# A change to a kernel

A Trainium2 kernel in Tile for eight cores. Each change is traced through the code before it is run; then its result is given, and at the end why.

## The inputs

From the reference program:

~~~python
D_MODEL = 1024
BATCH = 1
SEQ = 1024
DEPTH = 2
GRID_W = 64
CTX_LEN = 256
N_MIXERS = 2
D_RNN = 1024
RG_HEADS = 8
RG_BLOCK = D_RNN // RG_HEADS
RG_CONV = 4
RG_C = 8.0
POOL_WINDOWS = (2, 4, 8, 16)
N_POOL_GROUPS = len(POOL_WINDOWS)
POOL_GROUP = D_MODEL // N_POOL_GROUPS
D_FF = 3 * D_MODEL
FFN_CONV = 3
N_MOD = 6
N_RG_LAYERS = (DEPTH + 1) // 2
N_POOL_LAYERS = DEPTH // 2
EPS = 1e-6
kernel_name = "hybrid_rglru_pool_dit_trunk"
_drawn_inputs = setup_float32
def setup_float32(seed: int = 0) -> dict:
    key = jax.random.key(0)
    ks = iter(jax.random.split(key, 32))
    f32 = jnp.float32
    def nrm(shape, scale):
        return jax.random.normal(next(ks), shape, f32) * scale
    a0 = jax.random.uniform(next(ks), (N_RG_LAYERS, 2, D_RNN), f32, 0.9, 0.999)
    return {
        "x": nrm((BATCH, SEQ, D_MODEL), 1.0),
        "c": nrm((BATCH, D_MODEL), 1.0),
        "ctx": nrm((BATCH, CTX_LEN, D_MODEL), 1.0),
        "c_ctx": nrm((D_MODEL,), 1.0),
        "ada_w": nrm((DEPTH, D_MODEL, N_MOD * D_MODEL), 0.5 * D_MODEL ** -0.5),
        "ada_b": nrm((DEPTH, N_MOD * D_MODEL), 0.01),
        "norm_pre_mix": 1.0 + nrm((DEPTH, D_MODEL), 0.05),
        "norm_post_mix": 1.0 + nrm((DEPTH, D_MODEL), 0.05),
        "norm_pre_ffn": 1.0 + nrm((DEPTH, D_MODEL), 0.05),
        "norm_post_ffn": 1.0 + nrm((DEPTH, D_MODEL), 0.05),
        "rg_w_in": nrm((N_RG_LAYERS, D_MODEL, 2 * D_RNN), D_MODEL ** -0.5),
        "rg_conv_w": nrm((N_RG_LAYERS, RG_CONV, D_RNN), RG_CONV ** -0.5),
        "rg_conv_b": nrm((N_RG_LAYERS, D_RNN), 0.01),
        "rg_gate_a_w": nrm((N_RG_LAYERS, 2, RG_HEADS, RG_BLOCK, RG_BLOCK), RG_BLOCK ** -0.5),
        "rg_gate_a_b": nrm((N_RG_LAYERS, 2, D_RNN), 0.01),
        "rg_gate_x_w": nrm((N_RG_LAYERS, 2, RG_HEADS, RG_BLOCK, RG_BLOCK), RG_BLOCK ** -0.5),
        "rg_gate_x_b": nrm((N_RG_LAYERS, 2, D_RNN), 0.01),
        "rg_lambda": jnp.log(a0) - jnp.log1p(-a0),
        "rg_w_out": nrm((N_RG_LAYERS, D_RNN, D_MODEL), D_RNN ** -0.5),
        "pool_w": nrm((N_POOL_LAYERS, N_POOL_GROUPS, POOL_GROUP, POOL_GROUP), POOL_GROUP ** -0.5),
        "pool_b": nrm((N_POOL_LAYERS, D_MODEL), 0.01),
        "pool_scale": 1.0 + nrm((N_POOL_LAYERS, D_MODEL), 0.1),
        "ffn_w_up": nrm((DEPTH, D_MODEL, 2 * D_FF), D_MODEL ** -0.5),
        "ffn_conv_w": nrm((DEPTH, FFN_CONV, D_FF), FFN_CONV ** -0.5),
        "ffn_conv_b": nrm((DEPTH, D_FF), 0.01),
        "ffn_w_down": nrm((DEPTH, D_FF, D_MODEL), D_FF ** -0.5),
    }
def setup_float32(seed=0):
    import zlib
    import numpy as np
    out = dict(_drawn_inputs(seed))
    spreads = {}
    factors = {'ctx': 4.244,
     'norm_post_mix': 2.679,
     'norm_post_ffn': 2.917,
     'rg_conv_b': 6.093,
     'rg_gate_a_b': 39.289,
     'rg_gate_x_b': 23.543,
     'pool_b': 8.0,
     'ffn_conv_b': 8.0}
    for name, (base, spread) in spreads.items():
        noise = np.random.default_rng([zlib.crc32(name.encode()), seed]).standard_normal(out[name].shape)
        drawn = base * np.exp(spread * noise) if base else spread * noise
        out[name] = __import__('jax').numpy.asarray(drawn.astype(out[name].dtype))
    for name, factor in factors.items():
        out[name] = (out[name] * factor).astype(out[name].dtype)
    return out
def setup_inputs():
    return {k: jnp.asarray(v).astype(jnp.bfloat16) for k, v in setup_float32(0).items()}
~~~

## The kernel

This version passes the check below. Parts that the changes do not touch are left out, as marked.

~~~python
import numpy as np
import concourse.bass as bass
import concourse.tile as tile
from concourse import mybir
from concourse.libnrt import PhysicalAddress, get_dma_mask_from_physical, logical_to_physical_core_id
F32 = mybir.dt.float32
BF = mybir.dt.bfloat16
A = mybir.ActivationFunctionType
OP = mybir.AluOpType
ET = mybir.EngineType
GROUPS = [list(range(8))]
EPS = 1e-6
LNEXP = "natural_log_exp_and_others"
S8 = ("core_a", "core_b", "hbm")
CUT = ((0, 24), (24, 72), (72, 128))
WINDOWS = (2, 4, 8, 16)
PIECE = ((0, 80), (80, 128))
LEAD = 128 - CUT[1][1] - 2
RUN = LEAD + CUT[0][1] - 1
def input_shard_spec():
    return {
        "x": (None, S8, None),
# ... lines 23 to 40 left out
        def band(n):
            t = np.arange(n)
            lo, hi = np.clip(t - w // 2, 0, n), np.clip(t + w // 2, 0, n)
            s = np.arange(n)[:, None]
            return ((s >= lo[None]) & (s < hi[None])).astype(np.float32), (hi - lo).astype(np.float32)
# ... lines 46 to 57 left out
    ins = {k: t[tuple(slice(None) for _ in t.shape)] for k, t in ins.items()}
# ... lines 59 to 68 left out
def body(tc, nc, ins, out, tabs, pid, P):
    v, act, pe, gp, sp = nc.vector, nc.scalar, nc.tensor, nc.gpsimd, nc.sync
    def after(d, on):
        tc.add_manual_dep(
            d.ins, on.ins.name,
            mybir.DependencyInfo(mybir.DependencyClass.Sync, mybir.DependencyReason.DATA),
            reason="order")
        return d
    def pt(shape, dt, name, **kw):
        return P.tile(shape, dt, name=name, **kw)
    class Exchange:
        def __init__(self, outs_):
            self.outs = outs_
            self.cm = tc.collective(replica_groups=GROUPS, shared_outs=outs_, sems=len(outs_))
        def __enter__(self):
            self.cc = self.cm.__enter__()
            return self
        def __exit__(self, *a):
            return self.cm.__exit__(*a)
        def send(self, i, mine, **kw):
            n = self.cc.remote_dma_broadcast_einops(self.outs[i], mine, remote_sem=self.cc.sems[i], **kw)
            self.cc.wait_inc(self.cc.sems[i], n, acquire=[self.outs[i]])
    GATHER = dict(repeat="R p f -> S p R f")
# ... lines 92 to 110 left out
    def carve(o, shape):
        n = int(np.prod(shape[1:]))
        t = arenaC[:, o:o + n]
        return t.rearrange("p (k n) -> p k n", k=shape[1]) if len(shape) == 3 else t
    winr = carve(0, [128, 8, 128])
    wing = carve(1024, [128, 8, 128])
    wlr = carve(2048, [128, 8, 128])
    wlg = carve(3072, [128, 8, 128])
    wc = carve(4096, [128, 8, 128])
    gw = pt([128, 4, 128], BF, "gw")
    gp.dma_start(out=ra_[16:112, :], in_=ins["ada_b"].rearrange("l (a b) -> (l a) b", b=128))
    gp.dma_start(out=ra_[0:16, :], in_=ins["norm_pre_mix"].rearrange("l (a b) -> (l a) b", b=128))
    sp.dma_start(out=x_in[:], in_=ins["x"][0])
    sp.dma_start(out=r0[0:1, :], in_=ins["c"])
    sp.dma_start(out=r0[1:2, :], in_=ins["c_ctx"].rearrange("(a b) -> a b", a=1))
    sp.dma_start(out=adaA, in_=ins["ada_w"][0, :, 0:2048])
    sp.dma_start(out=winr, in_=wiv[:, :, bass.ds(pid * 128 + 1024, 128)])
    sp.dma_start(out=ctx_in, in_=ins["ctx"][0])
# ... lines 129 to 134 left out
        sp.dma_start(out=rs_[o:o + n, :], in_=src)
    gp.memset(ident[:], 0.0)
    gp.affine_select(out=ident[:], in_=ident[:], compare_op=OP.not_equal, fill=1.0, base=0,
                     pattern=[[-1, 128]], channel_multiplier=1)
# ... lines 139 to 146 left out
    parS = pt([128, 11], F32, "parS")
# ... lines 148 to 152 left out
    xT = [pt([128, 8, b - a], BF, f"xT{c}") for c, (a, b) in enumerate(CUT)]
    xall = [pt([128, 8, 8, b - a], BF, f"xall{c}", tag=f"xall{c}") for c, (a, b) in enumerate(CUT)]
    resT = pt([128, 8, 128], BF, "resT")
    x1T = pt([128, 8, 128], BF, "x1T")
    x1 = pt([128, 1024], BF, "x1")
    x2 = None
# ... lines 159 to 163 left out
    mod1 = pt([128, 48], F32, "mod1")
    def small(name, n=1, p=128):
        return pt([p, n], F32, name)
    def by_core(t, c):
        return t.rearrange("p (r t) -> p r t", r=8)[:, :, CUT[c][0]:CUT[c][1]]
    def cols(ps, c):
        return ps[:, 0:8 * (CUT[c][1] - CUT[c][0])]
    def cols_r(ps, c):
        return cols(ps, c).rearrange("p (r i) -> p r i", r=8)
    def halves(t):
        return [t[:, 0:512], t[:, 512:1024]]
    def adab(l, o, n):
        return parA[:, 16 + 48 * l + o:16 + 48 * l + o + n]
    def mcols(l, j):
        return mod0[:, 8 * j:8 * j + 8, 0] if l == 0 else mod1[:, 8 * j:8 * j + 8]
    def pool_rstd(parts, n, name):
        m = small(name + "_m", p=n)
        v.tensor_scalar(m[:], parts[0], parts[1], EPS, OP.add, OP.add)
        r = small(name + "_r", p=n)
        gp.tensor_tensor(r[:], m[:], mhalf[0:n, :], OP.pow)
        return r
    def prefetch(func):
        act.activation(junk[:], epsc[:], func)
    def warm(n, ps, on=None):
        for i in range(n):
            m = pe.matmul(ps[:, 0:512], lhsT=ones_s[:], rhs=wz[:], start=True, stop=True)
            if i == 0 and on is not None:
                after(m, on)
    def make_row(name, gate, gain, eng):
        gc = small(name + "_c", 8)
        eng.tensor_tensor(gc[:], gate, gain, OP.mult)
        hi = pt([128, 8], BF, name + "_hi")
        eng.tensor_copy(hi[:], gc[:])
        lo = small(name + "_lo", 8)
        eng.tensor_tensor(lo[:], gc[:], hi[:], OP.subtract)
        d = pt([128, 2, 8, 128], BF, name + "_d", tag="rowdiag")
        for i, t in enumerate((hi, lo)):
            eng.tensor_tensor(d[:, i], ident[:].unsqueeze(1).to_broadcast([128, 8, 128]),
                              t[:].unsqueeze(2).to_broadcast([128, 8, 128]), OP.mult)
        row = pt([128, 1024], F32, name)
        ps = {}
        def spread(h, ps_of):
            ps[h] = ps_of(f"{name}_p{h}")
            for i in range(2):
                pe.matmul(ps[h][:], lhsT=ones_s[:], rhs=d[:, i, 4 * h:4 * h + 4, :], start=(i == 0), stop=(i == 1))
        def finish(h):
            act.copy(row[:, 512 * h:512 * h + 512], ps[h][:])
        return row, spread, finish
    def load_up(l, gate):
        wv = ins["ffn_w_up"][l].rearrange("(k p) n -> p k n", p=128)
        for j in range(2):
            for q in range(2):
                d = sp.dma_start(out=wup[l][:, 4 * q:4 * q + 4, 384 * j:384 * j + 384],
                                 in_=wv[:, 4 * q:4 * q + 4, bass.ds(pid * 384 + 3072 * j, 384)])
                after(d, gate)
    def down_pieces(l):
# ... lines 220 to 222 left out
        def load(n, gate):
            for _ in range(min(n, len(todo))):
                m, q = todo.pop(0)
                after(sp.dma_start(out=ts[m][:, 2 * q:2 * q + 2, :], in_=wv[m][:, 2 * q:2 * q + 2, :]), gate)
        return ts, load
    def shift_col(l):
        sh = pt([128, 8], BF, f"shf{l}")
        gp.tensor_copy(sh[:], mcols(l, 3))
        return sh
    def up_bias(l, sh, ps):
        for m in range(6):
            for k in range(8):
                pe.matmul(ps[:, m:m + 1], lhsT=wup[l][:, k, 128 * m:128 * m + 128], rhs=sh[:, k:k + 1],
                          start=(k == 0), stop=(k == 7))
        b = small(f"upb{l}", 6)
        return b, lambda eng: (eng.copy if eng is act else eng.tensor_copy)(b[:], ps[:, 0:6])
    def up_fold(l):
        af = small(f"af{l}", 8)
        v.scalar_tensor_tensor(af[:], mcols(l, 4), 1.0, parB[:, 16 + 8 * l:24 + 8 * l], OP.add, OP.mult)
        def fold(ks, eng):
            for k in ks:
                w = wup[l][:, k, :]
                if eng is act:
                    act.activation(w, w, A.Copy, scale=af[:, k:k + 1])
                else:
                    v.tensor_scalar(w, w, af[:, k:k + 1], None, OP.mult)
        return fold
    with tc.sbuf_pool(name="rg", bufs=1) as B, tc.psum_pool(name="smps", bufs=2) as SM:
        def bt(shape, dt, name, **kw):
            return B.tile(shape, dt, name=name, **kw)
        def sm(shape, dt, name):
            return SM.tile(shape, dt, name=name, tag="sm")
        flat = lambda t: t[:].rearrange("p r k i -> p r (k i)")
        gA = bt([128, 8, 32], F32, "gA")
        call = bt([128, 8, 8, 32], BF, "call")
        ex = Exchange([gA[:]] + [flat(xall[c]) for c in range(3)] + [flat(call)])
        ex.__enter__()
        p0 = sm([128, 2], BF, "p0")
        pe.transpose(p0[:], r0[:], ident[0:2, 0:2])
        th0 = bt([128, 2], F32, "th0")
        s0 = [small(f"x0s{h}") for h in range(2)]
        act.activation(sq[:], x_in[:, 0:512], A.Square, scale=1.0 / 32.0, accum_out=s0[0][:])
        sqd = bt([128, 512], BF, "sqd")
        v.scalar_tensor_tensor(sqd[:], x_in[:, 512:1024], 1.0 / 1024.0, x_in[:, 512:1024], OP.mult, OP.mult,
                               accum_out=s0[1][:])
        act.activation(th0[:], p0[:], A.Tanh, scale=0.5)
        prefetch(A.Softplus)
        rx = pool_rstd([s0[0][:], s0[1][:]], 128, "x0")
        th1 = bt([128, 2], F32, "th1")
        v.tensor_scalar(th1[:], th0[:], 0.5, 0.5, OP.mult, OP.add)
        v.tensor_tensor(sil[:], th1[:], p0[:], OP.mult)
        zpool = tc.psum_pool(name="zps", bufs=1)
        Z = zpool.__enter__()
        def zt(name, n=512):
            return Z.tile([128, 512], F32, name=name)[:, 0:n]
        for h in range(2):
            v.tensor_scalar(halves(xhat)[h], halves(x_in)[h], rx[:], None, OP.mult)
        wps = zt("wps")
        warm(3, wps)
        mps = sm([128, 16, 2], F32, "mpsA")
        for i in range(16):
            pe.matmul(mps[:, i, :], lhsT=adaA[:, 128 * i:128 * i + 128], rhs=sil[:], start=True, stop=True)
        mA = bt([128, 32], F32, "mA")
        v.tensor_copy(mA[:], mps[:].rearrange("p i s -> p (i s)"))
        xp = sm([128, 8, 128], BF, "xp")
        for fb in range(8):
            pe.transpose(xp[:, fb, :], xhat[:, 128 * fb:128 * fb + 128], ident[:])
        for c in (0, 2, 1):
            v.tensor_copy(xT[c][:], xp[:, :, slice(*CUT[c])])
        for c in (None, 0, 2, 1):
            if c is None:
                ex.send(0, mA[:], **GATHER)
                continue
            ex.send(1 + c, xT[c][:].rearrange("p k i -> p (k i)"), **GATHER)
        sc0 = [small(f"c0s{h}", p=32) for h in range(2)]
        for h in range(2):
            act.activation((sq, sqb)[h][0:32, :], ctx_in[:, 512 * h:512 * h + 512], A.Square, scale=1.0 / 32.0,
                           accum_out=sc0[h][:])
        p1 = sm([128, 112], BF, "p1")
        pe.transpose(p1[:], ra_[:], ident[0:112, 0:112])
        warm(2, wps)
        p1s = sm([128, 11], BF, "p1s")
        pe.transpose(p1s[:], rs_[:], ident[0:11, 0:11])
        warm(3, wps)
        rl = bt([128, 9 * 128 + 4], BF, "rl")
        rc = bt([128, 259], BF, "rc")
        mAs = bt([128, 32], F32, "mAs")
        v.reduce_sum(mAs[:], gA[:].rearrange("p r f -> p f r"), axis=mybir.AxisListType.X)
        v.tensor_copy(parA[:], p1[:])
        v.tensor_tensor(mod0[:, 0:16, :], mAs[:].rearrange("p (i s) -> p i s", s=2),
                        adab(0, 0, 16).unsqueeze(2).to_broadcast([128, 16, 2]), OP.add)
        acol = bt([128, 2, 8], F32, "acol")
        shb = bt([128, 2, 8], BF, "shb")
        v.scalar_tensor_tensor(acol[:, 0], mod0[:, 8:16, 0], 1.0, parA[:, 0:8], OP.add, OP.mult)
        for s in range(2):
            gp.tensor_copy(shb[:, s], mod0[:, 0:8, s])
        rcx = pool_rstd([sc0[0][:], sc0[1][:]], 32, "c0")
        for k in range(8):
            if k < 7:
                v.tensor_scalar(wlr[:, k, :], winr[:, k, :], acol[:, 0, k:k + 1], None, OP.mult)
            else:
                act.activation(wlr[:, k, :], winr[:, k, :], A.Copy, scale=acol[:, 0, k:k + 1])
        chat = arenaC[0:32, 5120:6144]
        act.activation(chat, ctx_in[:], A.Copy, scale=rcx[:])
        v.scalar_tensor_tensor(acol[:, 1], mod0[:, 8:16, 1], 1.0, parA[:, 0:8], OP.add, OP.mult)
        cps = sm([128, 8, 32], BF, "cps")
        cT = bt([128, 8, 32], BF, "cT")
        rec = {c: zt(f"rec{c}") for c in (0, 2, 1)}
        rlv = rl[:, LEAD + 2:LEAD + 1026]
        pb = sm([128, 4], F32, "pb")
        zb = bt([128, 4], F32, "zb")
        def z_mm(c):
            for k in range(8):
                z = pe.matmul(cols(rec[c], c), lhsT=wlr[:, k, :], rhs=xall[c][:, :, k, :],
                              start=(k == 0), stop=(k == 7))
            return z
        def z_out(c):
            act.activation(by_core(rlv, c), cols_r(rec[c], c), A.Identity, bias=zb[:, 0:1])
        for s in range(2):
            for k in range(8):
                pe.matmul(pb[:, s:s + 1], lhsT=winr[:, k, :], rhs=shb[:, s, k:k + 1], start=(k == 0), stop=(k == 7))
        v.tensor_copy(zb[:, 0:2], pb[:, 0:2])
        z = z_mm(0)
        for fb in range(8):
            pe.transpose(cps[:, fb, :], chat[:, 128 * fb:128 * fb + 128], ident[0:32, 0:32])
        for k in range(8):
            v.tensor_scalar(wc[:, k, :], winr[:, k, :], acol[:, 1, k:k + 1], None, OP.mult)
        v.tensor_copy(cT[:], cps[:])
        v.tensor_copy(parS[:], p1s[:])
        hb = bt([128, 4], F32, "hb")
        v.tensor_scalar(hb[:], parS[:, 5:9], 0.5, None, OP.mult)
        dg = bt([128, 4, 128], BF, "dg")
        for k in range(4):
            v.tensor_scalar(dg[:, k, :], ident[:], parS[:, k:k + 1], None, OP.mult)
        for t, a, b, n in ((rl, LEAD + 2, LEAD + 1026, 9 * 128 + 4), (rc, 2, 258, 259)):
            v.memset(t[:, 0:a], 0.0)
            v.memset(t[:, b:n], 0.0)
        cl = bt([128, 2], F32, "cl")
        cln = bt([128, 2], F32, "cln")
        ex.send(4, cT[:].rearrange("p k i -> p (k i)"), **GATHER)
        for d in range(2):
            for j, key in enumerate(("rg_gate_a_w", "rg_gate_x_w")):
                after(sp.dma_start(out=gw[:, 2 * d + j, :], in_=ins[key][0, d, 0]), z)
        z = z_mm(2)
        ex.__exit__(None, None, None)
        z_out(0)
        spl = bt([128, 2], F32, "spl")
        act.activation(spl[:], parS[:, 9:11], A.Softplus, scale=-1.0)
        prefetch(A.Tanh)
        z_out(2)
        after(sp.dma_start(out=wing, in_=wiv[:, :, bass.ds(pid * 128, 128)]), z)
        after(sp.dma_start(out=adaB, in_=ins["ada_w"][0, :, 2048:6144]), z)
        for o, n, src in (
                (0, 16, ins["norm_post_mix"].rearrange("l (a b) -> (l a) b", b=128)),
                (16, 16, ins["norm_pre_ffn"].rearrange("l (a b) -> (l a) b", b=128)),
                (32, 16, ins["norm_post_ffn"].rearrange("l (a b) -> (l a) b", b=128)),
                (48, 18, ins["ffn_conv_w"].rearrange("l k (m b) -> (l k m) b", b=128)),
                (66, 6, ins["ffn_conv_b"].rearrange("l (m b) -> (l m) b", b=128))):
            after(sp.dma_start(out=rb_[o:o + n, :], in_=src), z)
        load_up(0, z)
        ub = bt([128, 1536], BF, "ub")
        cb = parS[:, 4:5]
        def runs(t, at, last):
            w = t[:, at:at + 9 * 128].rearrange("p (j i) -> p j i", i=128)
            return w[:, 0:8, RUN:128] if last else w[:, :, 0:RUN]
        UB = 256 - LEAD
        sa = [bt([128, 1280], BF, f"sa{k}", tag=tg)[:, 0:5 * RUN].rearrange("p (j i) -> p j i", i=RUN)
              for k, tg in enumerate(("w0", "m0", "w1", "m1"))]
        VJ = 5
        def tap(k):
            return runs(rl, k, False)[:, 0:VJ]
        act.activation(sa[1], tap(1), A.Identity, scale=parS[:, 1:2], bias=cb)
        v.tensor_scalar(sa[0], tap(0), parS[:, 0:1], None, OP.mult)
        v.scalar_tensor_tensor(sa[2], tap(2), parS[:, 2:3], sa[0], OP.mult, OP.add)
        v.scalar_tensor_tensor(sa[3], tap(3), parS[:, 3:4], sa[2], OP.mult, OP.add)
        v.tensor_tensor(runs(ub, UB, False)[:, 0:VJ], sa[1], sa[3], OP.add)
        v.tensor_scalar(cl[:], spl[:], 4.0, None, OP.mult)
        v.tensor_scalar(cln[:], spl[:], -4.0, None, OP.mult)
        z_mm(1)
        cva = zt("cva", (9 - VJ) * RUN).rearrange("p (j i) -> p j i", i=RUN)
        for k in range(4):
            pe.matmul(cva, lhsT=dg[:, k, :], rhs=runs(rl, k, False)[:, VJ:9], start=(k == 0), stop=(k == 3))
        z_out(1)
        act.activation(runs(ub, UB, False)[:, VJ:9], cva, A.Identity, bias=cb)
        cvl = sm([128, 8, 128 - RUN], F32, "cvl")
        for k in range(4):
            pe.matmul(cvl[:], lhsT=dg[:, k, :], rhs=runs(rl, k, True), start=(k == 0), stop=(k == 3))
        v.tensor_scalar(runs(ub, UB, True), cvl[:], cb, None, OP.add)
        zpool.__exit__(None, None, None)
        gpool = tc.psum_pool(name="rgps", bufs=2, reuse_waits="tile")
        PS = gpool.__enter__()
        def gate_tile(d, which):
            return PS.tile([128, 1536], F32, name=f"gt{d}{which}", tag="big")
        def gate_runs(ps, d, last):
            o, i = runs(ps, 256 - 256 * d, last), runs(ub, UB, last)
            n = 8 if last else 9
            edges = [e for e in ((0, 2, 6, n) if d == 0 else (0, 4, 8, 9)) if e <= n]
            for a, b in zip(edges, edges[1:]):
                pe.matmul(o[:, a:b], lhsT=gw[:, 2 * d, :], rhs=i[:, a:b], start=True, stop=True)
        def gate_mm(d, which):
            ps = gate_tile(d, which)
            base = 0 if d == 0 else 256
            cuts = (LEAD, 512, 1024, LEAD + 1280)
            for a, b in zip(cuts, cuts[1:]):
                pe.matmul(ps[:, a:b], lhsT=gw[:, 2 * d + which, :], rhs=ub[:, base + a - LEAD:base + b - LEAD],
                          start=True, stop=True)
            return ps
        def gate_act(ps, d, which):
            th = bt([128, 1280], BF, f"th{d}{which}", tag=f"thi{d}")
            act.activation(th[:], ps[:, LEAD:LEAD + 1280], A.Tanh, scale=0.5, bias=hb[:, 2 * which + d:2 * which + d + 1])
            return th
        thf = [bt([128, 1408], F32, f"th{d}0", tag=f"thr{d}") for d in range(2)]
        def th_part(d, part):
            if part is None:
                at = LEAD + 1024 * d
                o, i = thf[d][:, at:at + 256], gtc[:, d]
            else:
                o, i = (runs(t, 256 - 256 * d, part) for t in (thf[d], gt[d]))
            act.activation(o, i, A.Tanh, scale=0.5, bias=hb[:, d:d + 1])
        gt = [gate_tile(d, 0) for d in range(2)]
        for d in range(2):
            gate_runs(gt[d], d, False)
            th_part(d, False)
        for d in range(2):
            gate_runs(gt[d], d, True)
            th_part(d, True)
        rec3 = sm([128, 256], F32, "rec3")
        for k in range(8):
            pe.matmul(rec3[:], lhsT=wc[:, k, :], rhs=call[:, :, k, :], start=(k == 0), stop=(k == 7))
        v.tensor_scalar(rc[:, 2:258], rec3[:], zb[:, 1:2], None, OP.add)
        cvc = sm([128, 256], F32, "cvc")
        for k in range(4):
            pe.matmul(cvc[:], lhsT=dg[:, k, :], rhs=rc[:, k:k + 256], start=(k == 0), stop=(k == 3))
        v.tensor_scalar(ub[:, 0:256], cvc[:], cb, None, OP.add)
        gp.tensor_copy(ub[:, 1280:1536], ub[:, 0:256])
        gtc = sm([128, 2, 256], F32, "gtc")
        for d in range(2):
            pe.matmul(gtc[:, d], lhsT=gw[:, 2 * d, :], rhs=ub[:, 0:256], start=True, stop=True)
        for d in range(2):
            th_part(d, None)
        def exp_a(d, thr):
            a = bt([128, 1280], F32, f"a{d}")
            act.activation(a[:], thr, A.Exp, scale=cln[:, d:d + 1], bias=cln[:, d:d + 1])
            return a
        def tanh_t(d, thr):
            t = bt([128, 1280], BF, f"t{d}")
            act.activation(t[:], thr, A.Tanh, scale=cl[:, d:d + 1], bias=cl[:, d:d + 1])
            return t
        def w_of(d, thi):
            w = bt([128, 1280], BF, f"w{d}", tag=f"w{d}")
            v.scalar_tensor_tensor(w[:], thi[:], 1.0, ub[:, 256 * d:256 * d + 1280], OP.add, OP.mult)
            return w
        def q_of(d, a, eng):
            q = bt([128, 1280], BF, f"q{d}")
            eng.tensor_tensor(q[:], a[:], a[:], OP.mult)
            return q
        def v_of(d, q, t):
            v.scalar_tensor_tensor(t[:], q[:], 1.0, t[:], OP.add, OP.mult)
            return t
        thr0, thr1 = (t[:, LEAD:LEAD + 1280] for t in thf)
# ... lines 483 to 490 left out
        for k in range(8):
            v.tensor_scalar(wlg[:, k, :], wing[:, k, :], acol[:, 0, k:k + 1], None, OP.mult)
        q0 = q_of(0, a0, v)
        q1 = q_of(1, a1, gp)
        w0 = w_of(0, thi0)
        v0 = v_of(0, q0, t0)
        w1 = w_of(1, thi1)
        v1 = v_of(1, q1, t1)
        pbg = sm([128, 1], F32, "pbg")
        for k in range(8):
            pe.matmul(pbg[:], lhsT=wing[:, k, :], rhs=shb[:, 0, k:k + 1], start=(k == 0), stop=(k == 7))
        v.tensor_copy(zb[:, 2:3], pbg[:])
        mB = bt([128, 32], F32, "mB")
        mpsB = sm([128, 32], F32, "mpsB")
        for i in range(32):
            zB = pe.matmul(mpsB[:, i:i + 1], lhsT=adaB[:, 128 * i:128 * i + 128], rhs=sil[:, 0:1], start=True, stop=True)
        v.tensor_copy(zb[:, 2:3], pbg[:])
        gB = bt([128, 8, 32], F32, "gB")
        gM1 = bt([128, 8, 48], F32, "gM1")
        ex = Exchange([gB[:], gM1[:], gya[0][:], gya[1][:]])
        ex.__enter__()
        act.copy(mB[:], mpsB[:])
        ex.send(0, mB[:], **GATHER)
        wov = ins["rg_w_out"][0].rearrange("(k p) n -> p k n", p=128)
        for q in range(2):
            after(sp.dma_start(out=ada1[:, 3072 * q:3072 * q + 3072], in_=ins["ada_w"][1, :, 3072 * q:3072 * q + 3072]), zB)
        gpt = PS.tile([128, 1536], F32, name="gps", tag="big")
        gps = [gpt[:, 512 * c:512 * c + 512] for c in range(3)]
        for c in range(3):
            for k in range(8):
                zg = pe.matmul(cols(gps[c], c), lhsT=wlg[:, k, :], rhs=xall[c][:, :, k, :], start=(k == 0), stop=(k == 7))
        for q in range(4):
            after(sp.dma_start(out=w_out[:, 2 * q:2 * q + 2, :], in_=wov[:, 2 * q:2 * q + 2, :]), zg)
        xrp = sm([128, 8, 128], BF, "xrp")
        for fb in range(8):
            pe.transpose(xrp[:, fb, :], x_in[:, 128 * fb:128 * fb + 128], ident[:])
        pB = sm([128, 72], BF, "pB")
        pe.transpose(pB[:], rb_[:], ident[0:72, 0:72])
        mm1 = bt([128, 48], F32, "mm1")
        mps1 = PS.tile([128, 512], F32, name="mps1", tag="big")
        for i in range(48):
            pe.matmul(mps1[:, i:i + 1], lhsT=ada1[:, 128 * i:128 * i + 128], rhs=sil[:, 0:1], start=True, stop=True)
        half = 640
        def mul_w(d, lo, hi, b, w, eng=v):
            eng.tensor_tensor(b[:, lo:hi], b[:, lo:hi], w[:, lo:hi], OP.mult)
        def scan_part(d, lo, hi, b, h, a, first):
            if d == 0:
                init = 0.0 if first else h[:, lo - 1:lo]
                return v.tensor_tensor_scan(h[:, lo:hi], a[:, lo:hi], b[:, lo:hi], init, OP.mult, OP.add)
            init = 0.0 if first else h[:, hi:hi + 1]
            s = slice(hi - 1, lo - 1 if lo else None, -1)
            return v.tensor_tensor_scan(h[:, s], a[:, s], b[:, s], init, OP.mult, OP.add)
        m0, m1 = (bt([128, 1280], BF, f"m{d}", tag=f"m{d}") for d in range(2))
        h0, h1 = (bt([128, 1280], BF, f"h{d}", tag=f"thr{d}") for d in range(2))
        act.activation(m0[:, 0:half], v0[:, 0:half], A.Sqrt, scale=0.25)
        act.activation(m1[:, half:1280], v1[:, half:1280], A.Sqrt, scale=0.25)
        act.activation(m0[:, half:1280], v0[:, half:1280], A.Sqrt, scale=0.25)
        act.activation(m1[:, 0:half], v1[:, 0:half], A.Sqrt, scale=0.25)
        act.copy(parB[:], pB[:])
        act.copy(mm1[:], mps1[:, 0:48])
        mul_w(0, 0, half, m0, w0)
        scan_part(0, 0, half, m0, h0, a0, True)
        def fold_sum(g, dst, bias):
            for n in (4, 2, 1):
                gp.tensor_tensor(g[:, 0:n], g[:, 0:n], g[:, n:2 * n], OP.add)
            gp.tensor_tensor(dst, g[:, 0], bias, OP.add)
        fold_sum(gB, mod0[:, 16:48, 0], adab(0, 16, 32))
        mul_w(1, half, 1280, m1, w1, gp)
        mul_w(0, half, 1280, m0, w0, gp)
        mul_w(1, 0, half, m1, w1, gp)
        scan1 = scan_part(1, half, 1280, m1, h1, a1, True)
        scan_part(0, half, 1280, m0, h0, a0, False)
        ex.send(1, mm1[:], **GATHER)
        gg = bt([128, 1024], BF, "gg")
        for c in range(3):
            act.activation(by_core(gg[:], c), cols_r(gps[c], c), A.Gelu_apprx_tanh, bias=zb[:, 2:3])
        act.copy(resT[:], xrp[:])
        wps = PS.tile([128, 1536], F32, name="wps2", tag="big")
        warm(3, wps, on=scan1)
        ubias0, upb0 = up_bias(0, shift_col(0), sm([128, 512], F32, "ub0"))
        upb0(act)
        warm(5, wps)
        lat = [t.rearrange("p (r t) -> p r t", r=8) for t in (h0[:, 256:1280], h1[:, 0:1024], gg[:])]
        def out_part(i, rs, eng):
            lo, hi = ((0, C0), (C0, 128))[i]
            f, b, g = (t[:, rs, lo:hi] for t in lat)
            eng.tensor_tensor(gy[i][:, rs], f, b, OP.add)
            eng.tensor_tensor(gy[i][:, rs], gy[i][:, rs], g, OP.mult)
        gy = [bt([128, 8, n], BF, f"gy{i}") for i, n in enumerate((C0, 128 - C0))]
        out_part(1, slice(5, 8), gp)
        scan_part(1, 0, half, m1, h1, a1, False)
        out_part(0, slice(0, 8), v)
        out_part(1, slice(0, 5), v)
        for i in range(2):
            ex.send(2 + i, gy[i][:].rearrange("p r t -> p (r t)"), **A2A)
        ex.__exit__(None, None, None)
        Gf, Gf_spread, Gf_done = make_row("Gf0", mcols(0, 5), parB[:, 32:40], gp)
        fold_sum(gM1, mod1[:], adab(1, 0, 48))
        sh1 = shift_col(1)
        act.preload_act_table_set(LNEXP)
        gm = small("gm0", 8)
        v.tensor_tensor(gm[:], mcols(0, 2), parB[:, 0:8], OP.mult)
        up_fold(0)(range(8), v)
        gpool.__exit__(None, None, None)
    with tc.sbuf_pool(name="ffn", bufs=1, reuse_waits="tile") as C, \
            tc.psum_pool(name="fps", bufs=1, reuse_waits="tile") as PS:
        def ct(shape, dt, name, **kw):
            return C.tile(shape, dt, name=name, **kw)
        def ps_up(name, shape=(128, 512), dt=F32):
            return PS.tile(list(shape), dt, name=name, tag="up", bufs=6)
        def ps_y(name, shape=(128, 512)):
            return [PS.tile(list(shape), F32, name=f"{name}{h}", tag="y", bufs=2) for h in range(2)]
        def stage_feat(name, mm, gcol, xres, xnew, ex, base, loads, side, fill, late):
# ... lines 604 to 606 left out
            t = [dict() for _ in range(3)]
            def tmp(key, h):
                t[h][key] = ct([128, 8, ns[h]], BF, f"{name}{key}{h}", tag=f"st{key}{h}")
                return t[h][key]
            def mms(h, fbs):
                if h not in y:
                    y[h] = (PS.tile([128, 8, ns[h]], F32, name=f"{name}y{h}", tag="y", bufs=2) if h < 2
                            else ps_up(f"{name}y2", (128, 8, ns[h])))
                for fb in fbs:
                    mm(y[h], fb, h)
            def mean(h, i, key):
                msp[h, i] = ps_up(f"{name}ms{h}{i}", (128, ns[h]))
                for fb in range(8):
                    pe.matmul(msp[h, i][:], lhsT=ones_s[:], rhs=t[h][key][:, fb, :], start=(fb == 0), stop=(fb == 7))
            def rs(h, i):
                l = ct([128, 64], F32, f"{name}l{h}{i}", tag=f"stl{h}{i}")[:, 0:ns[h]]
                act.activation(l, msp[h, i][:], A.Ln, bias=epsc[:], scale=1.0 / 1024.0 if i else 1.0)
                r = ct([128, 64], BF, f"{name}r{h}{i}", tag=f"str{h}{i}")[:, 0:ns[h]]
                act.activation(r, l, A.Exp, scale=-0.5)
                return r.unsqueeze(1).to_broadcast([128, 8, ns[h]])
            def square(h):
                act.activation(tmp("sa", h)[:], y[h][:], A.Square, scale=1.0 / 32.0)
            def square2(h):
                v.tensor_tensor(tmp("sb", h)[:], xnew[:, :, hs[h]], xnew[:, :, hs[h]], OP.mult)
            def gain(h):
                v.tensor_tensor(tmp("yg", h)[:], y[h][:], gcol[:].unsqueeze(2).to_broadcast([128, 8, ns[h]]), OP.mult)
            def combine(h, r):
                tt = tmp("t", h)
                v.tensor_tensor(tt[:], t[h]["yg"][:], r, OP.mult)
                v.tensor_tensor(xnew[:, :, hs[h]], tt[:], xres[:, :, hs[h]], OP.add)
            def send(h, r):
                i = v.tensor_tensor(xT[h][:], xnew[:, :, hs[h]], r, OP.mult)
                ex.send(base + h, xT[h][:].rearrange("p k i -> p (k i)"), **GATHER)
                return i
            mms(0, range(8))
# ... lines 642 to 672 left out
            def step0():
                mean(1, 1, "sb")
                send(1, rs(1, 1))
            def step1():
                mean(2, 0, "sa")
                combine(2, rs(2, 0))
                square2(2)
            def mix2():
                mms(2, range(8))
                gain(2)
                square(2)
            def last():
                mean(2, 1, "sb")
                send(2, rs(2, 1))
                ex.__exit__(None, None, None)
            return {0: step0, 1: mix2, 3: step1, 6: last} if side else {0: step0, 1: step1, 5: last}
        def to_tokens(src, dst, name):
            ps = ps_up(name, (128, 1024), BF)
            for fb in range(8):
                pe.transpose(ps[:, 128 * fb:128 * fb + 128], src[:, fb, :], ident[:])
            act.copy(dst[:], ps[:])
        def ffn(l, wd, load_wd, ubias, name, steps):
            wf = wup[l]
            ub = [ct([128, 1026], BF, f"{name}u{m}", tag=f"ub{m}") for m in range(3)]
# ... lines 697 to 700 left out
            def up(j, c, nload):
                ps = ps_up(f"{name}up{j}{c}")
                for k in range(8):
                    i = pe.matmul(cols(ps, c), lhsT=wf[:, k, 128 * j:128 * j + 128], rhs=xall[c][:, :, k, :],
                                  start=(k == 0), stop=(k == 7))
                load_wd(nload, i)
                return ps
            def evac(ps, j, c):
                dst = ub[j][:, 1:1025] if j < 3 else vb[j - 3][:]
                act.activation(by_core(dst, c), cols_r(ps, c), A.Identity, bias=ubias[:, j:j + 1])
            def cw(k, m):
                o = 48 + 9 * l + 3 * k + m
                return parB[:, o:o + 1]
# ... lines 714 to 725 left out
            def gelu(m, c1):
                g = ct([128, 1024], BF, f"{name}g{m}", tag="g", bufs=2)
                act.activation(g[:], c1[:], A.Gelu_apprx_tanh)
                gl[m] = g
            def glu(m, ex):
                a = ct([128, 1024], BF, f"{name}a{m}", tag="a", bufs=2)
                i = v.tensor_tensor(a[:], gl[m][:], vb[m][:], OP.mult)
                ex.send(m, a[:], **A2A)
                return i
            for i in range(12):
                c, j = divmod(i, 6)
                evac(up(j, c, (2, 2, 2, 1, 1, 1)[j] if c else 0), j, c)
                if i in steps:
                    steps[i]()
                if i == max(steps):
                    prefetch(A.Gelu_apprx_tanh)
            ps = [up(j, 2, 1) for j in range(6)]
            rv = [ct([128, 8, 128], BF, f"{name}ra{m}", tag=f"ra{m}") for m in range(3)]
            with Exchange([t[:] for t in rv]) as ex:
                evac(ps[0], 0, 2)
                c0 = conv(0)
                evac(ps[1], 1, 2)
                gelu(0, c0)
                c1 = conv(1)
                evac(ps[2], 2, 2)
                evac(ps[3], 3, 2)
                gelu(1, c1)
                glu(0, ex)
                c2 = conv(2)
                evac(ps[4], 4, 2)
                glu(1, ex)
                gelu(2, c2)
                evac(ps[5], 5, 2)
                act.preload_act_table_set(LNEXP)
                last = glu(2, ex)
            return rv, last
        def down_tok(rv, wd, y):
            for m in range(3):
                for t, (lo, hi) in zip(y, YCUT):
                    for r in range(8):
                        pe.matmul(t, lhsT=rv[m][:, r, :], rhs=wd[m][:, r, lo:hi],
                                  start=(m == 0 and r == 0), stop=(m == 2 and r == 7))
        gate1 = []
        def mm_out(y, fb, h):
            lo, hi = CUT[h]
            for r in range(8):
                gate1.append(pe.matmul(y[:, fb, :], lhsT=w_out[:, r, 128 * fb:128 * fb + 128],
                                       rhs=gya[0][:, r, :] if h == 0 else gya[1][:, r, lo - C0:hi - C0], start=(r == 0), stop=(r == 7)))
        wd0, load_wd0 = down_pieces(0)
        pw = ct([128, 8, 256], BF, "pw")
        psc = ct([128, 1024], BF, "psc")
        pbr = ct([1, 1024], BF, "pbr")
        def load_pool(i):
            after(sp.dma_start(out=pw[:], in_=ins["pool_w"][0].rearrange("g (k p) n -> p (g k) n", p=128)), i)
            after(sp.dma_start(out=psc[:], in_=ins["pool_scale"].to_broadcast([128, 1024])), i)
            after(sp.dma_start(out=pbr[:], in_=ins["pool_b"]), i)
        ex = Exchange([flat(xall[c]) for c in range(3)])
        ex.__enter__()
        steps = stage_feat("T1", mm_out, gm, resT, x1T, ex, 0, lambda: load_wd0(2, gate1[0]), None,
                           (lambda: [Gf_spread(h, ps_up) for h in range(2)], lambda: None), load_pool)
        def step2():
            Gf_done(0)
            Gf_done(1)
        steps[4] = step2
        def step4():
            to_tokens(x1T, x1, "x1p")
        steps[6] = step4
        pbs = ct([128, 1024], BF, "pbs")
        gp.memset(pbs[:], 0.0)
        rv, first = ffn(0, wd0, load_wd0, ubias0, "f0", steps)
        YCUT = ((0, 512), (512, 768), (768, 1024))
        y = [t[:, 0:hi - lo] for t, (lo, hi) in zip(ps_y("f0y") + [ps_up("f0y2")], YCUT)]
        down_tok(rv, wd0, y)
        grp = pid // 2
        Q = pt([128, 8, 1024], BF, "Q", tag="big16")
        qv = tabs["q"][bass.ds(grp, 1)].rearrange("g (s p) n -> p (g s) n", p=128)
        for q in range(4):
            after(sp.dma_start(out=Q[:, 2 * q:2 * q + 2], in_=qv[:, 2 * q:2 * q + 2]), first)
        load_up(1, first)
        onehot = ct([128, 8], F32, "onehot")
        after(sp.dma_start(out=onehot[:], in_=tabs["oh"][bass.ds(pid, 1)].to_broadcast([128, 8])), first)
        ic = pt([128, 1024], F32, "ic", tag="rowdiag")
        after(sp.dma_start(out=ic[:], in_=tabs["ic"][bass.ds(grp, 1)].to_broadcast([128, 1024])), first)
        amod = small("amod", 8)
        v.scalar_tensor_tensor(amod[:], mcols(1, 1), 1.0, parA[:, 8:16], OP.add, OP.mult)
        wps = ps_up("wps4")
        warm(11, wps)
        x2 = pt([128, 1024], BF, "x2", tag="x2")
        yg = ct([128, 1024], F32, "T2yg", tag="yg")
        sy, sx = [small(f"T2sy{h}") for h in range(3)], [small(f"T2sx{h}") for h in range(2)]
        ey = small("T2ey")
        for h, (lo, hi) in enumerate(YCUT):
            act.activation(sqb[:, 0:hi - lo], y[h], A.Square, scale=1.0 / 32.0, accum_out=sy[h][:])
            v.tensor_tensor(yg[:, lo:hi], y[h], Gf[:, lo:hi], OP.mult)
            if h == 1:
                v.tensor_scalar(ey[:], sy[0][:], sy[1][:], EPS, OP.add, OP.add)
        def rstd(name, src, bias):
            r = small(name)
            act.activation(r[:], src, A.Ln, bias=bias)
            act.activation(r[:], r[:], A.Exp, scale=-0.5)
            return r
        r = rstd("T2r", sy[2][:], ey[:])
        t0 = ct([128, 512], BF, "T2t", tag="T2t")
        act.activation(t0[:], halves(yg)[0], A.Copy, scale=r[:])
        v.scalar_tensor_tensor(halves(x2)[1], halves(yg)[1], r[:], halves(x1)[1], OP.mult, OP.add)
        v.tensor_tensor(halves(x2)[0], t0[:], halves(x1)[0], OP.add)
        act.activation(sqb[:], halves(x2)[1], A.Square, scale=1.0 / 32.0, accum_out=sx[1][:])
        v.scalar_tensor_tensor(sq[:], halves(x2)[0], 1.0 / 1024.0, halves(x2)[0], OP.mult, OP.mult,
                               accum_out=sx[0][:])
        ex_ = small("T2ex")
        act.activation(ex_[:], sx[1][:], A.Identity, bias=epsc[:])
        r2 = rstd("T2r2", sx[0][:], ex_[:])
        v.tensor_scalar(xhat[:, 0:768], x2[:, 0:768], r2[:], None, OP.mult)
        act.activation(xhat[:, 768:1024], x2[:, 768:1024], A.Copy, scale=r2[:])
        xr = ct([128, 8, 128], BF, "xr")
        pr = [ct([128, 8, b - a], BF, f"pr{c}") for c, (a, b) in enumerate(CUT)]
        pT = [ct([128, 8, b - a], BF, f"pT{c}") for c, (a, b) in enumerate(CUT)]
        ex = Exchange([xr[:]] + [t[:] for t in pr] + [flat(xall[c]) for c in range(3)])
        ex.__enter__()
        if True:
            ex.send(0, xhat[:], **A2A)
# ... lines 847 to 881 left out
            def pool_out(c):
                v.scalar_tensor_tensor(pT[c][:], cols_r(pq[c], c), asel[:], by_core(ic[:], c), OP.mult, OP.mult)
                ex.send(1 + c, pT[c][:].rearrange("p r i -> p (r i)"), **A2A)
# ... lines 885 to 888 left out
        def side0():
            pool_mm(2, range(2))
            fold(range(2, 4), v)
        def after_first(i):
            pool_out(2)
            fold(range(5, 6), v)
        gate3 = []
        def mm_pool(y, fb, h):
            lo, hi = CUT[h]
            pe.matmul(y[:, fb, :], lhsT=pbs[:, 128 * fb:128 * fb + 128], rhs=ones_s[:, lo:hi], start=True, stop=False)
            for k in range(2):
                b = 2 * (fb // 2) + k
                gate3.append(pe.matmul(y[:, fb, :], lhsT=pws[:, b, 128 * (fb % 2):128 * (fb % 2) + 128],
                                       rhs=pr[h][:, b, :], start=False, stop=(k == 1)))
        wps = ps_up("wps6")
        steps = stage_feat("T3", mm_pool, gm1, resT, x1T, ex, 4, lambda: load_wd1(2, gate3[0]),
                           (side0, lambda: pool_mm(2, range(2, 8))),
                           (lambda: [warm(3, wps), fold(range(4, 5), v)], lambda: warm(1, wps)), after_first)
        def landing(h, g, tag, eng):
            lo, hi = PIECE[h]
            t = pt([128, 7, 512], BF, f"ev{h}{g}", tag=tag)[0:hi - lo]
            eng.memset(t, 0.0)
            return t
        dst = []
        xres = (x1, x2)
        def step4():
            for h, (lo, hi) in enumerate(PIECE):
                if h == 0:
                    dst.append([landing(0, 0, "big16", gp), landing(0, 1, "wup0", gp)])
                ps = ps_up(f"x3p{h}", (128, 1024), BF)
                for fb in range(8):
                    pe.transpose(ps[0:hi - lo, 128 * fb:128 * fb + 128], x1T[:, fb, lo:hi], ident[:])
                act.copy(xres[h][0:hi - lo, :], ps[0:hi - lo, :])
        steps[8] = step4
# ... lines 923 to 927 left out
        FBS = (slice(0, 6), slice(6, 8))
# ... lines 929 to 932 left out
        def clear(h):
            for g in range(2):
                pe.matmul(y[h][g].rearrange("p k i -> p (k i)"), lhsT=wz[:, 0:128],
                          rhs=wz[:, 0:(6, 2)[g] * np_[h]], start=True, stop=False)
        def down(h, m, fbs):
            for fb in fbs:
                for r in range(8):
                    pe.matmul(y[h][fb // 6][:, fb % 6, :], lhsT=wd1[m][:, r, 128 * fb:128 * fb + 128],
                              rhs=rv[m][:, r, slice(*PIECE[h])], start=False,
                              stop=(m == 2 and fb in (5, 7) and r == 7))
# ... lines 943 to 947 left out
            def gain(g):
                return v.tensor_tensor(yg_[:, FBS[g]], y[h][g],
                                       gm3[:, FBS[g]].unsqueeze(2).to_broadcast([128, (6, 2)[g], np_[h]]), OP.mult)
            def square(g):
                return act.activation(sa[:, FBS[g]], y[h][g], A.Square, scale=1.0 / 32.0)
# ... lines 953 to 956 left out
        def finish(h, sa, yg_):
            n = np_[h]
            if xop[h] is None:
                xop[h] = [PS.tile([128, 512], BF, name=f"xo{h}{g}", tag="y", bufs=2) for g in range(2)]
# ... lines 961 to 1009 left out
~~~

## The check

Each version is built for the chip and then run in the instruction-level simulator with its race detector on. The run must end, and the outputs must be finite and agree with the reference within bounds. A version can fail by a data race, a semaphore race, a deadlock, NaN or inf, wrong values, a read of memory that it has not written, or a refusal by the build. The simulator fills memory that was never written with NaN and refuses most reads of bytes that still belong to an earlier tile. Tile gives a tile its slot at its first write; tiles of one tag take their slots in the order in which the code first writes them, while other ready work may be reordered; a deadlock over slots is found when the kernel is built.

## Change 1, to the kernel above

~~~diff
--- before.py
+++ after.py
@@ -289,7 +289,7 @@
             pe.transpose(xp[:, fb, :], xhat[:, 128 * fb:128 * fb + 128], ident[:])
         for c in (0, 2, 1):
             v.tensor_copy(xT[c][:], xp[:, :, slice(*CUT[c])])
-        for c in (None, 0, 2, 1):
+        for c in (None, 0, 2):
             if c is None:
                 ex.send(0, mA[:], **GATHER)
                 continue
@@ -306,6 +306,7 @@
         warm(3, wps)
         rl = bt([128, 9 * 128 + 4], BF, "rl")
         rc = bt([128, 259], BF, "rc")
+        act.copy(parS[:], p1s[:])
         mAs = bt([128, 32], F32, "mAs")
         v.reduce_sum(mAs[:], gA[:].rearrange("p r f -> p f r"), axis=mybir.AxisListType.X)
         v.tensor_copy(parA[:], p1[:])
@@ -314,14 +315,11 @@
         acol = bt([128, 2, 8], F32, "acol")
         shb = bt([128, 2, 8], BF, "shb")
         v.scalar_tensor_tensor(acol[:, 0], mod0[:, 8:16, 0], 1.0, parA[:, 0:8], OP.add, OP.mult)
+        rcx = pool_rstd([sc0[0][:], sc0[1][:]], 32, "c0")
         for s in range(2):
             gp.tensor_copy(shb[:, s], mod0[:, 0:8, s])
-        rcx = pool_rstd([sc0[0][:], sc0[1][:]], 32, "c0")
         for k in range(8):
-            if k < 7:
-                v.tensor_scalar(wlr[:, k, :], winr[:, k, :], acol[:, 0, k:k + 1], None, OP.mult)
-            else:
-                act.activation(wlr[:, k, :], winr[:, k, :], A.Copy, scale=acol[:, 0, k:k + 1])
+            v.tensor_scalar(wlr[:, k, :], winr[:, k, :], acol[:, 0, k:k + 1], None, OP.mult)
         chat = arenaC[0:32, 5120:6144]
         act.activation(chat, ctx_in[:], A.Copy, scale=rcx[:])
         v.scalar_tensor_tensor(acol[:, 1], mod0[:, 8:16, 1], 1.0, parA[:, 0:8], OP.add, OP.mult)
@@ -338,17 +336,16 @@
             return z
         def z_out(c):
             act.activation(by_core(rlv, c), cols_r(rec[c], c), A.Identity, bias=zb[:, 0:1])
+        z_mm(0)
         for s in range(2):
             for k in range(8):
                 pe.matmul(pb[:, s:s + 1], lhsT=winr[:, k, :], rhs=shb[:, s, k:k + 1], start=(k == 0), stop=(k == 7))
         v.tensor_copy(zb[:, 0:2], pb[:, 0:2])
-        z = z_mm(0)
         for fb in range(8):
             pe.transpose(cps[:, fb, :], chat[:, 128 * fb:128 * fb + 128], ident[0:32, 0:32])
+        v.tensor_copy(cT[:], cps[:])
         for k in range(8):
             v.tensor_scalar(wc[:, k, :], winr[:, k, :], acol[:, 1, k:k + 1], None, OP.mult)
-        v.tensor_copy(cT[:], cps[:])
-        v.tensor_copy(parS[:], p1s[:])
         hb = bt([128, 4], F32, "hb")
         v.tensor_scalar(hb[:], parS[:, 5:9], 0.5, None, OP.mult)
         dg = bt([128, 4, 128], BF, "dg")
@@ -360,9 +357,7 @@
         cl = bt([128, 2], F32, "cl")
         cln = bt([128, 2], F32, "cln")
         ex.send(4, cT[:].rearrange("p k i -> p (k i)"), **GATHER)
-        for d in range(2):
-            for j, key in enumerate(("rg_gate_a_w", "rg_gate_x_w")):
-                after(sp.dma_start(out=gw[:, 2 * d + j, :], in_=ins[key][0, d, 0]), z)
+        ex.send(2, xT[1][:].rearrange("p k i -> p (k i)"), **GATHER)
         z = z_mm(2)
         ex.__exit__(None, None, None)
         z_out(0)
@@ -370,6 +365,9 @@
         act.activation(spl[:], parS[:, 9:11], A.Softplus, scale=-1.0)
         prefetch(A.Tanh)
         z_out(2)
+        for d in range(2):
+            for j, key in enumerate(("rg_gate_a_w", "rg_gate_x_w")):
+                after(sp.dma_start(out=gw[:, 2 * d + j, :], in_=ins[key][0, d, 0]), z)
         after(sp.dma_start(out=wing, in_=wiv[:, :, bass.ds(pid * 128, 128)]), z)
         after(sp.dma_start(out=adaB, in_=ins["ada_w"][0, :, 2048:6144]), z)
         for o, n, src in (
@@ -391,23 +389,28 @@
         VJ = 5
         def tap(k):
             return runs(rl, k, False)[:, 0:VJ]
+        rec3 = sm([128, 256], F32, "rec3")
+        for k in range(8):
+            pe.matmul(rec3[:], lhsT=wc[:, k, :], rhs=call[:, :, k, :], start=(k == 0), stop=(k == 7))
+        cva = zt("cva", (9 - VJ) * RUN).rearrange("p (j i) -> p j i", i=RUN)
+        for k in range(4):
+            pe.matmul(cva, lhsT=dg[:, k, :], rhs=runs(rl, k, False)[:, VJ:9], start=(k == 0), stop=(k == 3))
+        cvc = sm([128, 256], F32, "cvc")
+        for k in range(4):
+            pe.matmul(cvc[:], lhsT=dg[:, k, :], rhs=rc[:, k:k + 256], start=(k == 0), stop=(k == 3))
         act.activation(sa[1], tap(1), A.Identity, scale=parS[:, 1:2], bias=cb)
         v.tensor_scalar(sa[0], tap(0), parS[:, 0:1], None, OP.mult)
+        v.tensor_scalar(rc[:, 2:258], rec3[:], zb[:, 1:2], None, OP.add)
         v.scalar_tensor_tensor(sa[2], tap(2), parS[:, 2:3], sa[0], OP.mult, OP.add)
         v.scalar_tensor_tensor(sa[3], tap(3), parS[:, 3:4], sa[2], OP.mult, OP.add)
         v.tensor_tensor(runs(ub, UB, False)[:, 0:VJ], sa[1], sa[3], OP.add)
+        act.activation(runs(ub, UB, False)[:, VJ:9], cva, A.Identity, bias=cb)
+        v.tensor_scalar(ub[:, 0:256], cvc[:], cb, None, OP.add)
+        gp.tensor_copy(ub[:, 1280:1536], ub[:, 0:256])
         v.tensor_scalar(cl[:], spl[:], 4.0, None, OP.mult)
         v.tensor_scalar(cln[:], spl[:], -4.0, None, OP.mult)
         z_mm(1)
-        cva = zt("cva", (9 - VJ) * RUN).rearrange("p (j i) -> p j i", i=RUN)
-        for k in range(4):
-            pe.matmul(cva, lhsT=dg[:, k, :], rhs=runs(rl, k, False)[:, VJ:9], start=(k == 0), stop=(k == 3))
-        z_out(1)
-        act.activation(runs(ub, UB, False)[:, VJ:9], cva, A.Identity, bias=cb)
-        cvl = sm([128, 8, 128 - RUN], F32, "cvl")
-        for k in range(4):
-            pe.matmul(cvl[:], lhsT=dg[:, k, :], rhs=runs(rl, k, True), start=(k == 0), stop=(k == 3))
-        v.tensor_scalar(runs(ub, UB, True), cvl[:], cb, None, OP.add)
+        v.tensor_scalar(by_core(rlv, 1), cols_r(rec[1], 1), zb[:, 0:1], None, OP.add)
         zpool.__exit__(None, None, None)
         gpool = tc.psum_pool(name="rgps", bufs=2, reuse_waits="tile")
         PS = gpool.__enter__()
@@ -443,23 +446,18 @@
         for d in range(2):
             gate_runs(gt[d], d, False)
             th_part(d, False)
-        for d in range(2):
-            gate_runs(gt[d], d, True)
-            th_part(d, True)
-        rec3 = sm([128, 256], F32, "rec3")
-        for k in range(8):
-            pe.matmul(rec3[:], lhsT=wc[:, k, :], rhs=call[:, :, k, :], start=(k == 0), stop=(k == 7))
-        v.tensor_scalar(rc[:, 2:258], rec3[:], zb[:, 1:2], None, OP.add)
-        cvc = sm([128, 256], F32, "cvc")
-        for k in range(4):
-            pe.matmul(cvc[:], lhsT=dg[:, k, :], rhs=rc[:, k:k + 256], start=(k == 0), stop=(k == 3))
-        v.tensor_scalar(ub[:, 0:256], cvc[:], cb, None, OP.add)
-        gp.tensor_copy(ub[:, 1280:1536], ub[:, 0:256])
         gtc = sm([128, 2, 256], F32, "gtc")
         for d in range(2):
             pe.matmul(gtc[:, d], lhsT=gw[:, 2 * d, :], rhs=ub[:, 0:256], start=True, stop=True)
         for d in range(2):
             th_part(d, None)
+        cvl = sm([128, 8, 128 - RUN], F32, "cvl")
+        for k in range(4):
+            pe.matmul(cvl[:], lhsT=dg[:, k, :], rhs=runs(rl, k, True), start=(k == 0), stop=(k == 3))
+        v.tensor_scalar(runs(ub, UB, True), cvl[:], cb, None, OP.add)
+        for d in range(2):
+            gate_runs(gt[d], d, True)
+            th_part(d, True)
         def exp_a(d, thr):
             a = bt([128, 1280], F32, f"a{d}")
             act.activation(a[:], thr, A.Exp, scale=cln[:, d:d + 1], bias=cln[:, d:d + 1])
@@ -506,7 +504,7 @@
             zB = pe.matmul(mpsB[:, i:i + 1], lhsT=adaB[:, 128 * i:128 * i + 128], rhs=sil[:, 0:1], start=True, stop=True)
         v.tensor_copy(zb[:, 2:3], pbg[:])
         gB = bt([128, 8, 32], F32, "gB")
-        gM1 = bt([128, 8, 48], F32, "gM1")
+        gM1 = pt([128, 8, 48], F32, "gM1", tag="x2")
         ex = Exchange([gB[:], gM1[:], gya[0][:], gya[1][:]])
         ex.__enter__()
         act.copy(mB[:], mpsB[:])
@@ -585,8 +583,6 @@
             ex.send(2 + i, gy[i][:].rearrange("p r t -> p (r t)"), **A2A)
         ex.__exit__(None, None, None)
         Gf, Gf_spread, Gf_done = make_row("Gf0", mcols(0, 5), parB[:, 32:40], gp)
-        fold_sum(gM1, mod1[:], adab(1, 0, 48))
-        sh1 = shift_col(1)
         act.preload_act_table_set(LNEXP)
         gm = small("gm0", 8)
         v.tensor_tensor(gm[:], mcols(0, 2), parB[:, 0:8], OP.mult)
@@ -789,7 +785,14 @@
         steps[4] = step2
         def step4():
             to_tokens(x1T, x1, "x1p")
+            gp.tensor_copy(sh1[:], mcols(1, 3))
         steps[6] = step4
+        sh1 = pt([128, 8], BF, "shf1")
+        def step2():
+            Gf_done(0)
+            Gf_done(1)
+            fold_sum(gM1, mod1[:], adab(1, 0, 48))
+        steps[4] = step2
         pbs = ct([128, 1024], BF, "pbs")
         gp.memset(pbs[:], 0.0)
         rv, first = ffn(0, wd0, load_wd0, ubias0, "f0", steps)
~~~

### Trace

1. The diff, in order.
- The `ex.send(2, xT[1])` send moves from the first loop to after `ex.send(4, ...)`.
- The `parS` copy from `p1s` moves up and from `v` to `act`.
- `rcx` goes before the `shb` copies, and `wlr` k=7 goes to `v`.
- `z_mm(0)` goes before the `pb` matmuls, and the `cT` copy goes before `wc`.
- The `gw` loads move below `z_out(2)`, gated on the `z` of `z_mm(2)`.
- `rec3`, `cva` and `cvc` matmuls move above the taps, and the `rc` and `ub[:, 0:256]` writes move up among the taps.
- `z_out(1)` becomes a `v.tensor_scalar`.
- `cvl` and the last-run gates move below `gtc`.
- `gM1` moves to pool `P`, tag `x2`.
- `fold_sum(gM1, ...)` and the `sh1` copy move into `steps[4]` and `steps[6]` of the first feed-forward.

2. Send order. The sends are now 0, 1, 3, 4, 2, each with its own `sems[i]` and its own output. `xT[1]` is still written by the `for c in (0, 2, 1)` loop beforehand. `z_mm(1)` reads `xall[1]` after `ex.__exit__`. Every increment keeps its own semaphore, so no wait can be met by another send.

3. `parS`. `act.copy(parS[:], p1s[:])` follows the transpose that writes `p1s`. ScalarE may read bf16 PSUM and write fp32 SBUF. `hb`, `dg` and `spl` all read `parS` afterwards. `p1s` gives up its `sm` slot earlier than before, which helps `cps`. Closed by the copy's position.

4. `z` and the `gw` loads. `z_mm(0)` no longer assigns `z`, but every remaining `after(..., z)` comes below `z = z_mm(2)`. `gw` is first read in `gate_runs`, below the loads. `zb` is written before `z_out(0)` and after `pb`. No name is unbound here.

5. Slots of tag `sm`, `bufs=2`. First writes after `pb` and `cps` now run `rec3`, `cvc`, `gtc`, `cvl`. `rec3` needs one of `pb`/`cps` released: `pb` is read by the `zb` copy and `cps` by the `cT` copy, both earlier. `cvc` takes the other slot. `gtc` needs `rec3` read, by the `rc` tensor_scalar, and `cvl` needs `cvc` read, by the `ub[:, 0:256]` tensor_scalar. No cycle appears among the slots. The `zt` names remain `wps`, three `rec`, and `cva`: five banks beside two `sm`.

6. `rec3` inputs. `wc` is written by the eight `v.tensor_scalar` lines and `call` by send 4, both above. Sound.

7. `cva` inputs. `LEAD` = 128-72-2 = 54 and `RUN` = 54+24-1 = 77. The runs j=5..8 of `rl` lie in columns filled by `z_out(0)`, `z_out(2)` and the memsets, as these runs leave out the middle cut. `cva` preceded `z_out(1)` before the change too, so the bytes needed are those of cuts 0 and 2. Closed by the two `z_out` calls above.

8. `cvc` inputs: who writes `rc` before its first read? The writers of `rc`, in code order, are these. The memset loop entry `(rc, 2, 258, 259)` writes `rc[:, 0:2]` and `rc[:, 258:259]`. Then comes `v.tensor_scalar(rc[:, 2:258], rec3[:], zb[:, 1:2], None, OP.add)`.

The new code has
`pe.matmul(cvc[:], lhsT=dg[:, k, :], rhs=rc[:, k:k + 256], ...)`
before `act.activation(sa[1], ...)`, and the `rc[:, 2:258]` write comes after `v.tensor_scalar(sa[0], ...)`. So the read stands above the write in the code.

By hand: k=0 reads columns 0..255, of which 0 and 1 are zero and 2..255 unwritten. k=1 reads 1..256, with only column 1 written. k=2 reads 2..257, none written. k=3 reads 3..258, with only column 258 written.

9. Could the dependency tracking put the write first? It takes dependencies from the traced access history. The matmul is traced first, so the later `rc` write becomes a write after that read and must wait for all four matmuls. The wrong order is therefore enforced on every schedule, and there is no race. `rc` is a single tile with its own name as its tag, made once in `B` and used for nothing before; its interior holds no data of its own.

10. The consequence runs on: `cvc` feeds `v.tensor_scalar(ub[:, 0:256], cvc[:], cb, ...)`, then `ub[:, 1280:1536]`, then `gtc`, both thresholds and the scans. Unwritten bytes are NaN in the simulator, so NaN would follow if the read itself were let through. The read of unwritten memory comes first.

11. `ub` overlaps. With `UB` = 202, run j=0 writes 202..278 and j=8 writes 1226..1302. The context writes to 0..255 and 1280..1535 still come after both run writes, and overwrite the overlap as before. The `cvl` runs cover 279..329 up to 1175..1225, disjoint from both. In `thf`, the context part d=0 covers 54..309 and the last runs start at 333; for d=1 it covers 1078..1333 and the last runs end at 1023. Moving them after it changes no value.

12. `z_out(1)` on `v`: one PSUM input, an fp32 per-partition scalar and a bf16 SBUF output, which VectorE may do. `cvl` and `gate_runs(..., True)` read the middle cut below it.

13. `gM1` is 8·48·4 = 1536 bytes and `x2` is 1024·2 = 2048 bytes, one tag. `gM1` is last read in the new `step2` at i=4, while `x2` is first written after `ffn(0, ...)`. `mod1` is then read by the `sh1` copy at i=6 and by `amod` after the call. The second `steps[4] = step2` replaces the first and still calls `Gf_done` twice. Sound in the printed lines.

14. Weighing: the `cvc` read of `rc[:, 2:258]` before any write is certain on every schedule and comes early in the kernel. Nothing else found fails. The forecast is a read of never-written memory, with NaN as its downstream form.

Verdict before the run: it reads memory that it has not written, or goes out of bounds (chance of passing: 2 in 100).

### Result

The version read memory that it had not written, or went out of bounds.

~~~text
concourse.bass_interp.WorkerFailure: Worker process crashed during simulation: 1 (exit code 1), 2 (exit code 1), 5 (exit code 1), 6 (exit code 1), 7 (exit code 1), 8 (exit code 1)
Worker 1 raised RuntimeError: Attempt to read data for sbuf tensor rc_252 (id: 59) accessed memory that's partially uninitialized
(The other workers' errors are in this exception's `raised`, and on stderr.)
~~~

## Trying a fix

Step 8 found it: `rc_252` is the tile `rc`, partially uninitialized because the four `cvc` matmuls read it while only columns 0, 1 and 258 are written. The repair must put the `rc[:, 2:258]` write between the `rec3` and `cvc` matmuls, which keeps both early.

~~~diff
--- before.py
+++ after.py
@@ -396,4 +396,5 @@
         for k in range(4):
             pe.matmul(cva, lhsT=dg[:, k, :], rhs=runs(rl, k, False)[:, VJ:9], start=(k == 0), stop=(k == 3))
+        v.tensor_scalar(rc[:, 2:258], rec3[:], zb[:, 1:2], None, OP.add)
         cvc = sm([128, 256], F32, "cvc")
         for k in range(4):
@@ -401,5 +402,4 @@
         act.activation(sa[1], tap(1), A.Identity, scale=parS[:, 1:2], bias=cb)
         v.tensor_scalar(sa[0], tap(0), parS[:, 0:1], None, OP.mult)
-        v.tensor_scalar(rc[:, 2:258], rec3[:], zb[:, 1:2], None, OP.add)
         v.scalar_tensor_tensor(sa[2], tap(2), parS[:, 2:3], sa[0], OP.mult, OP.add)
         v.scalar_tensor_tensor(sa[3], tap(3), parS[:, 3:4], sa[2], OP.mult, OP.add)
~~~

The tracked order becomes `rec3`, `rc`, `cvc`, so all of columns 0 to 258 are written before the taps read them. The write needs only `rec3` and `zb`, both earlier, and no tile or slot is added. `cva` reads columns that `z_out(0)`, `z_out(2)` and the memsets fill. The remaining risk is a fault that the first one hid, mainly `gM1` sharing tag `x2` with a tile in a left-out line. Chance of passing: 86 in 100.

The patched version passed the check.

The pass confirms that the order `rec3`, `rc`, `cvc` ends the fault and shows nothing behind it; the patched version was not run on a chip. The patch cures: `cvc` now depends on the write of its data. All three groups of matmuls stay above the taps. Only the `rc` write leaves its place after the first two taps, so `sa[0]` now follows it in the code. The forecast's left-out tile of tag `x2` was a guess.

## Why change 1 failed

The deciding rule is how dependencies are tracked: they follow the order in which the lines are traced. A write traced after the matmuls that read its bytes waits for them, and no schedule can put it first. In the kernel before the change, the write stood between `rec3` and `cvc`.

A chip would be harmed too: the enforced order has TensorE read whatever bytes lie there, and these reach `ub[:, 0:256]`, the gates and the scans as wrong values. That is not run.

The trace in hindsight. Step 8 decided it, with the right columns, and step 9 showed that the order is enforced on every schedule. The message names `rc` and so confirms the read of step 8; step 9 rests on the tracking rule, since one run shows only one schedule.

One phrase in step 10 is false: "both thresholds". `gtc` feeds `th_part`, which applies `A.Tanh`, so these are tanh gate values. Step 1 is also off in one place: the `ub[:, 0:256]` write stands below the last tap and the sum of the taps, and only the `rc` write stands among them.

The failing run stopped before any output could be compared, so it tested neither the moved sends, the early `p1s` copy nor the `gM1` tag to the end. The patched version keeps them all, the second `step2` included, and passes with them together. Step 13 says "in the printed lines", as part of `stage_feat` is left out.

To carry over. When a block of matmuls is hoisted above elementwise work, list for each moved read the columns already written under that name at its new place. A tile whose edges alone are memset is still unwritten inside.
